# A change to a kernel

A Trainium2 kernel in raw Bass. Each change is traced through the code before it is run; then its result is given, and at the end why.

## The inputs

From the reference program:

~~~python
D_MODEL = 1024
BATCH = 1
SEQ = 256
DEPTH = 2
EPS = 1e-6
D_FF = -(-8 * D_MODEL // (3 * 256)) * 256
POOL_WINDOWS = (2, 4, 8, 16)
POOL_WIDTH = D_MODEL // 2
POOL_GROUP = POOL_WIDTH // len(POOL_WINDOWS)
HGRN_HEADS = 4
HGRN_DK = 128
HGRN_DV = (D_MODEL // 2) // HGRN_HEADS
HGRN_CHUNK = 64
HGRN_KW = HGRN_HEADS * HGRN_DK
HGRN_VW = HGRN_HEADS * HGRN_DV
HYB_IN = POOL_WIDTH + 2 * HGRN_KW + 2 * HGRN_VW
HYB_OUT = POOL_WIDTH + HGRN_VW
DIL_GROUPS = ((128, 1), (512, 4), (2048, 16))
ATT_HEADS_PER_GROUP = 8
ATT_HEAD_DIM = 64
ATT_GROUP_WIDTH = ATT_HEADS_PER_GROUP * ATT_HEAD_DIM
N_ATT_HEADS = len(DIL_GROUPS) * ATT_HEADS_PER_GROUP
ATT_QKV = 3 * len(DIL_GROUPS) * ATT_GROUP_WIDTH
ATT_OUT = ATT_GROUP_WIDTH
REL_BUCKETS = 32
REL_MAX_DIST = 2048
N_HYB = (DEPTH + 1) // 2
N_ATT = DEPTH // 2
D_MIX = D_MODEL
FOX_HEADS = 8
FOX_HEAD_DIM = 64
FOX_WIDTH = FOX_HEADS * FOX_HEAD_DIM
Q_BLOCK = 128
S5_WIDTH = D_MIX - FOX_WIDTH
S5_GROUP = 16
S5_STATE = 64
def setup_inputs(seed=0):
    out = dict(first_inputs(seed))
    for name, value in second_inputs(seed + 1).items():
        if name != "x":
            out[name + "_2"] = value
    return out
def setup_inputs(seed=0):
    import zlib
    import numpy as np
    out = dict(_drawn_inputs(seed))
    spreads = {}
    factors = {'s5_a_re_2': 64.0,
     's5_a_im_2': 33.464,
     's5_log_dt_2': 41.136,
     's5_b_re_2': 40.496,
     's5_b_im_2': 38.424,
     's5_c_re_2': 51.176,
     's5_c_im_2': 43.112,
     's5_b_glu_2': 52.529,
     'mlstm_conv_b_2': 27.375,
     'mlstm_i_bias_2': 36.987,
     'moe_b_group_2': 22.079,
     'moe_b_expert_2': 26.955}
    for name, (base, spread) in spreads.items():
        noise = np.random.default_rng([zlib.crc32(name.encode()), seed]).standard_normal(out[name].shape)
        drawn = base * np.exp(spread * noise) if base else spread * noise
        out[name] = jnp.asarray(drawn.astype(out[name].dtype))
    for name, factor in factors.items():
        out[name] = (out[name] * factor).astype(out[name].dtype)
    return out
~~~

## The kernel

This version passes the check below. Parts that the changes do not touch are left out, as marked.

~~~python
import math
from contextlib import ExitStack
import numpy as np
import concourse.bass as bass
from concourse import mybir
ALU = mybir.AluOpType
ACTF = mybir.ActivationFunctionType
F32 = mybir.dt.float32
F32R = mybir.dt.float32r
I32 = mybir.dt.int32
AX = mybir.AxisListType
P = 128
S = 256
D = 1024
# ... lines 15 to 18 left out
LOOK = 3
# ... lines 20 to 24 left out
DN_ALPHA = 4.0 ** 0.25
# ... lines 26 to 37 left out
    out, at = {}, 0
# ... lines 39 to 45 left out
def weight_plan():
# ... lines 47 to 52 left out
        for at, count in ranges:
# ... lines 54 to 64 left out
    def rows(name, count):
# ... lines 66 to 110 left out
PLAN, FIRST = weight_plan()
# ... lines 112 to 117 left out
STAGES = list(FIRST)
ADA_PARTS = [(0, 1), (0, 0), (1, 1), (1, 0), (0, 2), (2, 1), (2, 0), (1, 2), (3, 1), (3, 0), (2, 2), (3, 2)]
ROWS_LOADED = 12
def ada_plan():
    step, total, end = {}, {}, {}
    at = 1
    for p, rate in ((2, 1), (3, 2), (4, 2), (5, 1), (6, 1), (7, 1), (8, 1), (9, 1), (10, 1), (11, 1)):
# ... lines 125 to 131 left out
        last = at + 7 // rate
        if part == 2:
            last = max(last, FIRST[STAGES[n]] + ROWS_LOADED + 8)
        total[last + 1] = p
        end[last + (3 if p < 5 else 4)] = p
        at = last + (4 if p < 5 else 5)
    return step, total, end
ADA_STEP, ADA_TOTAL, ADA_END = ada_plan()
# ... lines 140 to 143 left out
def ada_places():
    piece = {x: n for n, xs in ADA_STEP.items() for x in xs}
    place, count, before, load = [], [], [], {}
    times, last = {}, {}
# ... lines 148 to 167 left out
        last[i] = x
    return place, count, before, load
ADA_PLACE, ADA_COUNT, ADA_BEFORE, ADA_LOAD = ada_places()
def raw_plan():
    place, count, before = [], [], []
    last, times, near, far = {}, {}, 0, 0
    for n, (_, kind, _, _, _) in enumerate(PLAN):
# ... lines 175 to 184 left out
        last[x] = n
# ... lines 186 to 189 left out
        self.sem, self.n = sem, 0
class Own:
    def __init__(self, e, sig):
        self.e, self.sig, self.last = e, sig, None
    def __call__(self, ins, sig=None):
        sig = sig or self.sig
        ins.then_inc(sig.sem, 1)
        sig.n += 1
        self.last = (sig.sem, sig.n)
        return self.last
    def frees(self, ins, u):
        sem, n = u.free
        ins.then_inc(sem, 1)
        self.last = (sem, n)
        return self.last
    def wait(self, at=None):
        sem, n = at or self.last
        self.e.wait_ge(sem, n)
class Use:
    def __init__(self, b, fill, free, before, piece):
        self.b, self.fill, self.free, self.before, self.piece = b, fill, free, before, piece
class Ring:
    def __init__(self, base, fill, free):
        self.base, self.fill, self.free = base, fill, free
        size = len(fill)
        self.i, self.filled, self.freed, self.prior, self.uses = 0, [0] * size, [0] * size, [None] * size, {}
    def take(self, tag, piece, k=1, fill=None, free=None):
# ... lines 217 to 219 left out
        before = []
# ... lines 221 to 223 left out
        last = b + k - 1
# ... lines 225 to 234 left out
        self.uses[tag] = u
        return u
def v3(ap, n):
    return ap.rearrange("p (a b) -> p a b", a=n)
def v4(ap, n, m):
    return ap.rearrange("p (a b c) -> p a b c", a=n, b=m)
def rep(ap, n):
    return ap.unsqueeze(1).to_broadcast([ap.shape[0], n, ap.shape[1]])
# ... lines 243 to 246 left out
        self.t, self.at, self.end = t, at, end
    def take(self, n):
        at = self.at
# ... lines 250 to 252 left out
def build(nc, a, out):
    ctx = ExitStack()
    with ctx:
        def sb(name, cols, dt=F32):
            return ctx.enter_context(nc.sbuf_tensor(name, [P, cols], dt))
# ... lines 258 to 263 left out
        def sig(name):
            return Sig(ctx.enter_context(nc.semaphore(name)))
        PSA = ctx.enter_context(nc.psum_tensor("PSA", [P, 2048], F32))
        PSB = ctx.enter_context(nc.psum_tensor("PSB", [P, 2048], F32))
        XT = sb("XT", 2048)
# ... lines 269 to 271 left out
        GH = sb("GH", 2048, F32R)
        GLF = plain("GLF", 2048)
        GL = sb("GL", 2048, F32R)
        ACC = sb("ACC", 1024)
        AD = sb("AD", 2048)
        T1R = rounded("T1R", 2048)
        T1 = sb("T1", 2048)
        T2R = rounded("T2R", 2048)
        T2 = sb("T2", 2048)
        RS = sb("RS", 1024)
        MC = sb("MC", 168)
        SM = sb("SM", 800)
# ... lines 284 to 296 left out
        s_hi, s_lo, s_used = sig("s_hi_made"), sig("s_lo_made"), sig("s_piece_used")
        s_adastep = sig("s_ada_step")
        s_act, s_dve, s_pool = sig("s_act_step"), sig("s_dve_step"), sig("s_pool_step")
        s_sq, s_t2, s_xl, s_diag, s_mu = (sig(f"s_{n}_made") for n in ("sq", "t2", "xl", "diag", "mu"))
        s_xn, s_v, s_y, s_upd, s_fin = (sig(f"s_{n}_made") for n in ("xn", "v", "y", "upd", "fin"))
        s_gh, s_gl = sig("s_gh_made"), sig("s_gl_made")
        ring = Ring(0, [sig(f"s_bank{i}_filled").sem for i in range(4)], [sig(f"s_bank{i}_free").sem for i in range(4)])
        pring = Ring(6, [sig(f"s_bank{i}_filled").sem for i in (6, 7)], [sig(f"s_bank{i}_free").sem for i in (6, 7)])
        def par(name, a0=0, n=None, p=P):
            at, w = PO[name]
            n = w - a0 if n is None else n
            return PR[0:p, at + a0:at + a0 + n]
        def cst(name, a0=0, n=None, p=P):
            at, w = CO[name]
            n = w - a0 if n is None else n
            return CT[0:p, at + a0:at + a0 + n]
        ident, onesd = cst("ident"), cst("onesd")
        xh, xl = v3(XH[:, :], 8), v3(XL[:, :], 8)
        gh, gl = v3(GH[:, :], 8), v3(GL[:, :], 8)
        t2 = v3(T2[:, :], 8)
        junk, diag = T2[:, :], v3(T2[:, 1792:2048], 2)
        post_row = (T1[:, 1536:2048], T2[:, 1536:2048])
        ln_g, ln_b = AD[:, 0:1024], AD[:, 1024:2048]
        csil, csil_d = SM[:, 8:16], SM[:, 0:8]
        st_post, st_pre, st_ln = (MC[:, 96 + 24 * i:120 + 24 * i] for i in range(3))
        def bank(b, lo=0, hi=512, p=P, p0=0):
            t = PSA if b < 4 else PSB
            o = (b % 4) * 512
            return t[p0:p0 + p, o + lo:o + hi]
        def quarter(t, b):
            return t[:, 512 * b:512 * b + 512]
# ... lines 328 to 336 left out
        ends = sorted(list(FIRST.values())[1:] + [len(PLAN)])
        def used(n):
            stage = sum(1 for x in ends if x <= n)
            if n + 1 in ends:
                return s_y.sem, 4 * (stage + 1)
            return s_used.sem, n + 1 - stage
        GLB, at = {}, 0
# ... lines 344 to 347 left out
        STAGE = {n: i for i, n in enumerate(FIRST)}
# ... lines 349 to 414 left out
        rl = v3(SM[:, 600:640], 2)
# ... lines 416 to 430 left out
        s_csil, s_dif, s_lev, s_sqh = (sig(f"s_{n}_made") for n in ("csil", "dif", "level", "sqh"))
        s_rh, s_yh, s_e0, s_gates = (sig(f"s_{n}_made") for n in ("rh", "yh", "e0", "gates"))
        s_ahyb, s_brows = sig("s_hyb_act"), sig("s_brow_made")
        s_neg, s_exp, s_val, s_td = (sig(f"s_{n}_made") for n in ("neg", "exp", "val", "td"))
        s_s5a, s_s5d, s_s5b, s_s5p = sig("s_s5_act"), sig("s_s5_dve"), sig("s_s5_blk"), sig("s_s5_pool")
        s_trig, s_ang, s_grot, s_ys = (sig(f"s_{n}_made") for n in ("trig", "ang", "grot", "ys"))
        s_rows = sig("s_headrows_made")
        s_lsa, s_lsd, s_cpos = sig("s_logsig_act"), sig("s_logsig_dve"), sig("s_cpos_made")
        s_glua, s_pad, s_conv, s_silu = (sig(f"s_{n}_made") for n in ("glua", "pad", "conv", "silu"))
        s_md, s_msb, s_mg, s_mh = (sig(f"s_{n}_made") for n in ("mdec", "msb", "mg", "mh"))
        s_rd, s_ra = sig("s_route_dve"), sig("s_route_act")
# ... lines 442 to 447 stand in the diff
            if stage == 0:
                return []
            return [(s_xn.sem, 4 * stage)] if stage <= 4 else [(s_v.sem, 4 * (stage - 4))]
        block = ctx.enter_context(nc.Block())
        @block.tensor
        def _(e):
            taken = [0]
            def mm(o, l, r, start, stop, skip=False):
                return e.matmul(o, l, r, start=start, stop=stop, skip_group_check=skip)
            def mm3(o, lh, ll, rh, rl, start, stop):
                e.matmul(o, lh, rh, start=start, stop=False, skip_group_check=True)
                e.matmul(o, lh, rl, start=False, stop=False, skip_group_check=True)
                return e.matmul(o, ll, rh, start=False, stop=stop, skip_group_check=True)
            def use(tag, k=1, of=ring, fill=None, free=None):
                u = of.take(tag, taken[0] - 1, k, fill, free)
                for sem, n in u.before:
                    e.wait_ge(sem, n)
                return u
# ... lines 466 to 483 left out
            def piece():
                n = taken[0]
                if n in ADA_TOTAL:
                    ada_total(ADA_TOTAL[n])
                taken[0] += 1
                e.wait_ge(s_lo.sem, n + 1)
                return n, hi_slot(n), lo_slot(n)
# ... lines 491 to 527 left out
            def tokens(tag):
                u = use(tag, fill=used(taken[0] + 1))
                u.piece = taken[0] + 1
                half_of_tokens(u, 0)
                half_of_tokens(u, 1)
            def down(i, made, first, last):
                n, h, l = piece()
                e.wait_ge(s_gl.sem, made)
                for b in range(4):
                    ts, fs = slice(b // 2 * P, b // 2 * P + P), slice(b % 2 * 512, b % 2 * 512 + 512)
                    t = mm3(bank(4 + b), gh[:, i, ts], gl[:, i, ts], h[:, fs], l[:, fs], first, last)
                    if last:
# ... lines 540 to 545 stand in the diff
                    o = j % each * 256
                    if o == 0:
                        u = use(("tp", st, j), free=(s_t2.sem, 8 * st + j + each))
                    if j % 4 == 0:
# ... lines 550 to 555 left out
            def pre(n):
                if n:
                    busy(17)
                into_features(STAGES[n], XT, (diag[:, 0, :], diag[:, 1, :]), [(s_diag.sem, 2 * n + 2)] * 2, 1 if n else 2)
            def wait_sums_read(stage):
                for sem, n in psb_free(stage):
                    e.wait_ge(sem, n)
# ... lines 563 to 568 stand in the diff
                for x in range(n):
                    t = e.transpose(bank(u.b + x // 4, (x % 4) * P, (x % 4) * P + P), src[:, x * P:(x + 1) * P], ident)
                t.then_inc(u.fill[0], 1)
            def turn_out(stage, src, tiles):
                us = [use((stage, "tf", f), free=(s_gl.sem, GLB[stage] + f // 2 + 1)) for f in range(0, 4, 2)]
                for m in range(2):
                    e.wait_ge(s_ot.sem, tiles + m + 1)
                    for f in range(4):
                        u = us[f // 2]
                        t = e.transpose(bank(u.b, f % 2 * 256 + m * P, f % 2 * 256 + m * P + P),
                                        src[:, m * 512 + f * P:m * 512 + (f + 1) * P], ident)
# ... lines 580 to 662 left out
            u = use("rb", 2, free=(s_yh.sem, 1))
# ... lines 664 to 672 left out
            def gated(stage, n, aside):
                for i in range(n + 1):
# ... lines 675 to 679 left out
                    if i:
                        if i == 1:
                            aside(-1)
                            wait_sums_read(STAGE[stage])
# ... lines 684 to 729 left out
            wait_sums_read(STAGE["att"])
# ... lines 731 to 759 left out
            into_features("fox", XT, (ident, ident), [(s_xn.sem, 15), (s_xn.sem, 16)])
            u = use("fgate")
            e.wait_ge(s_foxg.sem, 16)
            for k in range(8):
                e.wait_ge(s_t2.sem, 8 * STAGE["fox"] + k + 1)
# ... lines 765 to 802 left out
            wait_sums_read(STAGE["fox"])
            e.wait_ge(s_rows.sem, 4)
            def fox_scores(i):
# ... lines 806 to 809 left out
                u = use(("fs", i), free=(s_exp.sem, 16 + i + 1))
# ... lines 811 to 846 left out
            for s in range(2):
                down(s, GLB["fox"] + 1, s == 0, False)
            us = [use(("glu", s)) for s in range(2)]
            e.wait_ge(s_glu.sem, 32)
            e.wait_ge(s_ys.sem, 1)
            gate_units(us, range(3))
            down(2, GLB["fox"] + 2, False, False)
            s5_out(3)
# ... lines 855 to 873 stand in the diff
                e.wait_ge(s_oh.sem, l + 1)
                mm(bank(u.b, 0, 4), onesd, r_oh[:, 0, :], True, False)
                mm(bank(u.b, 0, 4), onesd, r_oh[:, 1, :], False, True)
# ... lines 877 to 880 left out
            def gather(l, j):
                u = use((("moe", l), "in", j), 2, free=(s_xlj.sem, 2 * NJOB * l + 2 * j + 2))
                e.wait_ge(s_xp.sem, 2 * l + 2)
                e.wait_ge(s_pick.sem, 2 * NJOB * l + 2 * j + 2)
                for k in range(8):
                    for m in range(2):
                        t = mm(PSA[:, u.b * 512 + k * P:u.b * 512 + k * P + P], T1[:, m * 1024 + k * P:m * 1024 + k * P + P],
# ... lines 888 to 897 left out
            def moe(l):
# ... lines 899 to 911 left out
                def turn_product(i):
                    u = use((stage, "turned", i), free=(s_gl.sem, GLB[stage] + i + 1))
# ... lines 914 to 917 left out
                def expert_down(i):
                    j, x = divmod(i, 4)
                    if x == 0:
                        wait_sums_read(STAGE[stage])
                        if j >= 2:
                            e.wait_ge(s_eol.sem, 2 * NJOB * l + 2 * j - 2)
                    for kk in range(2):
                        n, h, lo = piece()
                        e.wait_ge(s_gl.sem, GLB[stage] + i + 1)
                        g = 2 * (i % 2) + kk
                        for half in range(2):
                            fs = slice(512 * half, 512 * half + 512)
                            t = mm3(bank(4 + 2 * (j % 2) + half), gh[:, g, 0:P], gl[:, g, 0:P], h[:, fs], lo[:, fs],
# ... lines 931 to 935 left out
                def put_back(j, low, made):
                    for b in range(4):
                        u = ring.uses[stage, "back", b]
                        e.wait_ge(made.sem, 2 * NJOB * l + 2 * j + b % 2 + 1)
                        t = mm(bank(u.b), eperm[j][:, b // 2 * P:b // 2 * P + P], quarter(eouts[j][low], b % 2),
# ... lines 941 to 947 stand in the diff
                busy(6)
                for i in range(NTURN + 1):
                    j, x = divmod(i, 4)
                    if i < NTURN:
                        u = use((stage, "gu", i), fill=used(taken[0] + 3))
                        u.piece = taken[0] + 3
# ... lines 954 to 966 left out
                    if i == NTURN:
                        for b in range(4):
                            use((stage, "back", b), fill=(s_y.sem, 4 * STAGE[stage] + b + 1),
                                free=(s_v.sem, 4 * (2 * l + 1) + b + 1))
# ... lines 971 to 982 left out
            u = use("mgate", free=(s_mg.sem, 2))
            e.wait_ge(s_mlsg.sem, 64)
            for k in range(8):
                e.wait_ge(s_t2.sem, 8 * STAGE["mls"] + k + 1)
                t = mm(bank(u.b, 0, 256, p=40), mls_gates(k), t2[:, k, :], k == 0, k == 7)
            t.then_inc(u.fill[0], 1)
            def mls_project(p, kind):
                if kind < 2:
                    features(("mqk", p, kind), "mls", free=(s_pad.sem, 4 * p + 2 * kind + 2))
# ... lines 992 to 1028 left out
            wait_sums_read(STAGE["mls"])
            for i in range(18):
# ... lines 1031 to 1036 left out
                if i < 12:
                    mls_project(i // 4 + 1, i % 4)
                elif i < 17:
                    busy(2)
# ... lines 1041 to 1051 stand in the diff
            A = Own(e, s_act)
            high, known = [0], [0]
            def act(o, i, f, bias=0.0, scale=1.0, accum=None):
                if accum is None:
                    return e.activation(o, i, f, bias=bias, scale=scale)
                return e.activation(o, i, f, bias=bias, scale=scale, accum_out=accum)
            def hi_to(n):
                while high[0] <= min(n, KNOWN[known[0]]):
                    m = high[0]
                    high[0] += 1
                    e.wait_ge(s_raw[RAW_PLACE[m]].sem, 16 * RAW_COUNT[m])
                    if m >= NSPLIT:
                        sem, k = used(m - NSPLIT)
                        e.wait_ge(sem, k)
                    A(e.copy(hi_slot(m), raw_slot(m)), s_hi)
            def filled(u):
                if u.piece >= 0:
                    hi_to(u.piece + LOOK)
                e.wait_ge(*u.fill)
            def stage_done(stage, j):
                hi_to(ends[STAGE[stage]] - 1 + LOOK)
                e.wait_ge(s_y.sem, 4 * STAGE[stage] + j + 1)
            def square(out, src, sum_, bias=0.0):
                A(act(out, src, ACTF.Square, bias=bias, scale=1.0 / 32.0, accum=sum_), s_sq)
# ... lines 1076 to 1081 left out
            def pre(n):
                for b in range(4):
                    if n:
                        e.wait_ge(s_xn.sem, 4 * (n - 1) + b + 1)
                    square(quarter(junk, b), quarter(XT, b), st_pre[:, b:b + 1])
                shift, sc = MC[:, n * 24:n * 24 + 8], MC[:, n * 24 + 8:n * 24 + 16]
                if n == 0:
                    hi_to(0)
                e.wait_ge(*(ring if n else pring).uses["ada", ADA_PARTS.index((n, 0))].free)
                for j in range(8):
                    if n == 0 and j == 4:
                        hi_to(1)
                    keep_features(n, j, sc[:, j:j + 1], shift[:, j:j + 1])
            def post(n, stage):
# ... lines 1096 to 1101 stand in the diff
                    e.wait_ge(s_mu.sem, 2 * k + m + 1)
                    square(junk[:, m * 1024:m * 1024 + 1024], XT[:, m * 1024:m * 1024 + 1024], st_ln[:, 8 + m:9 + m],
                           st_ln[:, 6 + m:7 + m])
                if k < 3:
                    for j in range(8):
                        keep_features(5 + k, j, par("lng", k * 8 + j, 1), par("lnb", k * 8 + j, 1))
            def keep_turned(i, n, dst, val):
# ... lines 1109 to 1113 left out
                e.copy(dst[:, 0:n * P], PSB[:, o:o + n * P]).then_inc(u.free[0], 1)
# ... lines 1115 to 1162 left out
            def gate(stage, i):
                u = ring.uses[stage, "g", i]
                filled(u)
                if i >= 2:
                    e.wait_ge(s_gl.sem, GLB[stage] + i - 1)
# ... lines 1168 to 1259 left out
            def keep_projected(name, half, dst):
                u = ring.uses[name, half]
                filled(u)
                if name in ("fq", "fk"):
                    for x in range(2):
                        here = slice(64 * x, 64 * x + 64)
                        t = act(dst[x][here, 2 * half:2 * half + 2, :], v3(bank(u.b, p=64, p0=64 * x), 2), ACTF.Copy,
                                scale=0.125 if name == "fq" else 1.0)
# ... lines 1268 to 1304 left out
            hi_to(FIRST["fox"] + 19)
            high_out("fox")
            hi_to(FIRST["fox"] + 20)
            e.wait_ge(*ring.uses["s5y", 2].free)
            A(act(YS[:, 0:3, :], YS[:, 0:3, :], ACTF.Gelu_apprx_tanh), s_ys)
            hi_to(FIRST["fox"] + 23)
            e.wait_ge(*ring.uses["s5y", 3].free)
            A(act(YS[:, 3, :], YS[:, 3, :], ACTF.Gelu_apprx_tanh), s_ys)
            for s in range(2):
                u = ring.uses["glu", s]
                filled(u)
                act(fqf[:, 2 * s, :], bank(u.b, 0, 256), ACTF.Sigmoid, bias=par("bglu", 2 * s, 1))
                A.frees(act(fqf[:, 2 * s + 1, :], bank(u.b, 256, 512), ACTF.Sigmoid, bias=par("bglu", 2 * s + 1, 1)), u)
# ... lines 1318 to 1324 stand in the diff
                    u = ring.uses[stage, "in", j]
                    filled(u)
                    for half in range(2):
                        A(e.copy(xh[:, 4 * half:4 * half + 4, j % 2 * P:j % 2 * P + P], v3(bank(u.b + half), 4)), s_xhj)
                def placed(j):
# ... lines 1330 to 1332 left out
                    A.frees(e.copy(ecount[j], bank(u.b, 256, 260)), u)
                def keep_sums(j):
                    n = FIRST[stage] + 24 * j + (27 if j < NJOB - 1 else 23)
                    hi_to(n + LOOK)
                    for half in range(2):
                        if half and j < NJOB - 1:
                            e.wait_ge(*used(n))
# ... lines 1340 to 1347 stand in the diff
                A(act(r_ex, r_g4, ACTF.Exp), s_ra)
                gathered(0)
                known[0] = l + 1
                hi_to(FIRST[stage])
                e.wait_ge(s_rx.sem, 2 * l + 2)
                A(act(r_p2, r_p2, ACTF.Exp), s_ra)
                for i in range(NTURN + 1):
                    j, x = divmod(i, 4)
                    if i:
# ... lines 1357 to 1359 left out
                        A(e.copy(gh[:, g:g + 2, 0:P], v3(bank(u.b, 0, 256), 2)), s_gh)
# ... lines 1361 to 1404 left out
            for i in range(17):
                if i < 16:
# ... lines 1407 to 1412 left out
                    A(act(mDb[i % 2][:, 0:n], bank(u.b, 256, 256 + n), ACTF.Exp,
                          bias=mnm[:, qt * 16 + h:qt * 16 + h + 1]), s_md)
# ... lines 1415 to 1419 left out
                    silus(i // 4 + 1)
                    open_gates(i // 4 + 1)
            for x in range(2):
# ... lines 1423 to 1429 stand in the diff
        def _(e):
            V = Own(e, s_dve)
            low, known = [0], [0]
            meanwhile, later = [], []
            def ts(o, i, s1, s2, op0, op1=None):
                if op1 is None:
                    return e.tensor_scalar(o, i, s1, None, op0)
                return e.tensor_scalar(o, i, s1, s2, op0, op1)
            def stt(o, i, s, j, op0, op1):
                return e.scalar_tensor_tensor(out=o, in0=i, scalar=s, in1=j, op0=op0, op1=op1)
            def tt(o, i, j, op):
                return e.tensor_tensor(o, i, j, op)
# ... lines 1442 to 1445 left out
            def lo_to(n):
                while low[0] <= min(n, KNOWN[known[0]]):
                    m = low[0]
                    low[0] += 1
                    e.wait_ge(s_hi.sem, m + 1)
                    V(tt(lo_slot(m), raw_slot(m), hi_slot(m).bitcast(F32), ALU.subtract), s_lo)
                    for x in ADA_STEP.get(m, ()):
                        ada_step(x)
                    if m in ADA_END:
                        ada_end(ADA_END[m])
                    for g in meanwhile:
                        next(g, None)
            def filled(u):
                if u.piece >= 0:
                    lo_to(u.piece + LOOK)
                e.wait_ge(*u.fill)
            def stage_done(stage, j):
                lo_to(ends[STAGE[stage]] - 2 + LOOK)
                e.wait_ge(s_y.sem, 4 * STAGE[stage] + j + 1)
# ... lines 1465 to 1491 left out
            def rsqrt(v, y, t, sig=None):
                c = math.sqrt(0.375)
                V.wait()
                V(ts(y.bitcast(I32), v.bitcast(I32), -0.5, RSQRT_SEED, ALU.mult, ALU.add))
                V.wait()
                V(tt(t, y, y, ALU.mult))
                V.wait()
                V(stt(t, t, c, v, ALU.mult, ALU.mult))
                V.wait()
                V(stt(t, t, -1.25 / c, t, ALU.add, ALU.mult))
                V.wait()
                V(stt(y, t, 1.875, y, ALU.add, ALU.mult))
                V.wait()
                V(tt(t, y, y, ALU.mult))
                V.wait()
                V(stt(t, t, -0.5, v, ALU.mult, ALU.mult))
                V.wait()
                V(stt(y, t, 1.5, y, ALU.add, ALU.mult), sig)
            def rms(st, made):
                v, y, t = st[:, 12:14], st[:, 14:16], st[:, 16:18]
                s = v3(st[:, 0:4], 2)
                e.wait_ge(s_sq.sem, made)
# ... lines 1514 to 1520 left out
            def split_features(st):
                at = [None] * 8
                for j in range(8 + 1):
                    if j < 8:
                        e.wait_ge(s_t2.sem, 8 * st + j + 1)
                        at[j] = V(e.tensor_copy(xh[:, j, :], t2[:, j, :]))
                    i = j - 1
                    if i >= 0:
                        V.wait(at[i])
                        V(tt(xl[:, i, :], t2[:, i, :], xh[:, i, :].bitcast(F32), ALU.subtract), s_xl)
# ... lines 1531 to 1535 left out
            def post(n, stage):
                V.wait()
                for b in range(4):
                    stage_done(stage, b)
                    e.wait_ge(s_sq.sem, 8 * n + 4 + b + 1)
                    V(tt(quarter(T1, b), bank(4 + b), quarter(RS, b % 2), ALU.mult))
                y = rms(st_post, 8 * n + 8)
                V.wait()
                for b in range(4):
                    V(stt(quarter(XT, b), quarter(T1, b), y[:, b // 2:b // 2 + 1], quarter(XT, b),
                          ALU.mult, ALU.add), s_xn)
                if n == 3:
                    lo_to(ends[n] - 1 + LOOK)
                    split_features(4)
            def normed(k, y):
                e.wait_ge(s_lnrow.sem, 32 * (k + 1))
                for m in range(2):
                    tile = slice(m * 1024, m * 1024 + 1024)
# ... lines 1554 to 1579 stand in the diff
                for m in range(2):
                    tile = slice(m * 1024, m * 1024 + 1024)
                    if k < 3:
                        V(ts(T1[:, tile], XT[:, tile], nmu[:, m:m + 1], None, ALU.add))
                    else:
                        V(stt(T1[:, tile], XT[:, tile], nmu[:, m:m + 1], ln_g, ALU.add, ALU.mult))
# ... lines 1586 to 1599 stand in the diff
                    V(stt(quarter(XT, b), quarter(T1, b), y[:, b // 2:b // 2 + 1], quarter(ln_b, b % 2),
                          ALU.mult, ALU.add), s_fin)
            def low_of(made, a_, b_, src):
                e.wait_ge(s_gh.sem, made)
                V(tt(gl[:, a_:b_, :], src, gh[:, a_:b_, :].bitcast(F32), ALU.subtract), s_gl)
            e.wait_ge(s_in.sem, 32)
            e.wait_ge(s_csil.sem, 1)
            V(ts(csil_d, csil, float(D), None, ALU.mult))
            V(tt(h_e0, par("lbl"), par("lbl"), ALU.subtract), s_e0)
# ... lines 1609 to 1964 left out
            lo_to(FIRST["fox"] + 19)
            low_out("fox")
            next(states, None)
            next(states, None)
            for n in range(FIRST["fox"] + 20, FIRST["fox"] + 23):
                next(states, None)
                lo_to(n)
            for _ in states:
                pass
            lo_to(FIRST["fox"] + 23)
            s5_skip(3)
            for s in range(2):
                lo_to(ring.uses["glu", s].piece + LOOK)
# ... lines 1978 to 1984 stand in the diff
                def onehot(o, x, top, sig=None):
                    V.wait()
                    V(tt(o, x, wide(top, 4), ALU.is_equal))
                    V.wait()
                    V(tt(o, o, rep(r_order, 2), ALU.mult))
                    V.wait()
                    V(red(r_m1, o, ALU.max))
                    V.wait()
                    V(tt(o, o, wide(r_m1, 4), ALU.is_equal), sig)
                for x in range(4):
# ... lines 1995 to 2008 stand in the diff
                V.wait()
                V(stt(r_c, bank(u.b, 0, 4), 128.5 / D, r_c1, ALU.is_ge, ALU.add))
                V.wait()
                V(scan(r_end, r_c, r_zero, ALU.add, ALU.add))
                V.wait()
                V(tt(r_le, rep(r_end, NJOB), wide(cst("tt", 0, NJOB), 4), ALU.is_le))
# ... lines 2015 to 2017 left out
                V.frees(stt(r_qq, rep(r_base, 2), float(P) / D, v3(bank(u.b, 4, 12), 2), ALU.mult, ALU.add), u)
                V.wait()
                V(ts(r_job, r_gam, 3.0, None, ALU.min), s_gam)
# ... lines 2021 to 2061 left out
            def pick(l, j):
                if j >= 2:
                    e.wait_ge(*ring.uses[("moe", l), "places", j - 2].fill)
# ... lines 2065 to 2082 left out
            def moe(l):
                stage = ("moe", l)
                route(l)
                for i in range(NTURN + 1):
                    j, x = divmod(i, 4)
                    if i:
                        u = ring.uses[stage, "turned", i - 1]
                        filled(u)
                        e.wait_ge(s_gh.sem, GLB[stage] + i)
# ... lines 2092 to 2157 left out
            for i in range(16):
# ... lines 2159 to 2166 left out
                V.frees(e.scalar_tensor_tensor(out=sbf, in0=bank(u.b, 0, n), scalar=128.0 ** -0.5,
                                               in1=mDb[i % 2][:, 0:n], op0=ALU.mult, op1=ALU.mult,
                                               accum_out=mden[:, i:i + 1]), u)
# ... lines 2170 to 2177 left out
                V(ts(sbf, sbf, d, None, ALU.mult), s_msb)
# ... lines 2179 to 2181 left out
                if i < 12 and i % 4 == 2:
                    keep_values(i // 4 + 1)
                if i % 4 == 1 and i >= 5:
                    heads_out((i - 5) // 2)
# ... lines 2186 to 2192 stand in the diff
        def _(e):
            G = Own(e, s_pool)
            e.wait_ge(s_y.sem, 12)
            G(e.memset(blk, 0.0), s_s5p)
        @block.sync
        def _(e):
# ... lines 2199 to 2226 left out
            def load_ada(x):
# ... lines 2228 to 2235 left out
                elif i >= 22:
                    e.wait_ge(s_y.sem, 4)
                e.dma_start(ada_at[i], a["ada_w"][n // 2, n % 2][k * P:(k + 1) * P, part * 1024:(part + 1) * 1024]).then_inc(
                    s_ada[i].sem, 16)
            def row(dst, r, at, landed):
                n = dst.shape[1]
                e.dma_start(dst, a["rows"][r:r + 1, at:at + n].to_broadcast([P, n])).then_inc(landed.sem, 16)
# ... lines 2243 to 2247 left out
            def norm_rows(k):
                if k:
                    e.wait_ge(s_upd.sem, k)
# ... lines 2251 to 2259 left out
            for m in range(2):
                e.dma_start(XT[:, m * 1024:(m + 1) * 1024], a["x"][m * P:(m + 1) * P, :]).then_inc(s_x.sem, 16)
# ... lines 2262 to 2270 left out
            for n in range(len(PLAN)):
# ... lines 2272 to 2274 left out
                if n + NRAW == FIRST["ffn", 0] + 6:
                    e.wait_ge(s_y.sem, 4)
# ... lines 2277 to 2284 left out
                if n + NRAW == FIRST["fox"] - 8:
                    e.wait_ge(s_y.sem, 12)
# ... lines 2287 to 2301 left out
            for b in range(4):
                e.wait_ge(s_fin.sem, b + 1)
                e.dma_start(out[b // 2 * P:b // 2 * P + P, b % 2 * 512:b % 2 * 512 + 512], quarter(XT, b)).then_inc(
                    s_out.sem, 16)
            e.wait_ge(s_out.sem, 64)
def shape_constants():
# ... lines 2308 to 2310 left out
        at, n = CO[name]
# ... lines 2312 to 2315 left out
    hm = []
# ... lines 2317 to 2343 left out
def kernel(**inputs):
# ... lines 2345 to 2355 left out
        at, n = PO[name]
# ... lines 2357 to 2372 left out
    rb = np.concatenate([f["moe_b_group_2"], f["moe_b_expert_2"].reshape(2, 16)], 1).reshape(1, 40)
# ... lines 2374 to 2379 left out
    wr = np.concatenate([f["moe_w_group_2"].reshape(2, 8, P, 4),
# ... lines 2381 to 2383 left out
    at = AO["relb"][0]
    ax[0:32, at:at + 24] = f["rel_bias"]
    nc = bacc.Bacc("TRN2", target_bir_lowering=False, num_devices=1)
    rows = np.concatenate([f["ada_b"].reshape(4, 3, D)[:, 2], f["norm_post"].reshape(4, D),
# ... lines 2388 to 2397 left out
~~~

## The check

Each version is built for the chip and then run in the instruction-level simulator with its race detector on. The run must end, and the outputs must be finite and agree with the reference within bounds. A version can fail by a data race, a semaphore race, a deadlock, NaN or inf, wrong values, a read of memory that it has not written, or a refusal by the build. The simulator fills memory that was never written with NaN and refuses most reads of bytes that still belong to an earlier tile. The race detector takes semaphore waits and drains, with what follows from them, as order. Queue order serves between TensorE's matmuls and transposes, except in the row-tile case below; on another engine it does not order a compute instruction's write after an earlier compute instruction's read, whatever the distance. It also counts as data races, when nothing orders them, two engines on one PSUM bank and 32-partition quadrant, reads included; two matmuls from different row tiles of one tiling mode into one bank and quadrant; and two Pool instructions in which different Q7 cores both read or both write the same 16 partitions, the cores being counted from each operand's start partition. A wait on an engine's compute instruction covers its earlier compute instructions. Most reads of SBUF or PSUM bytes last written under another tensor's name are refused, padding included.

## Change 1, to the kernel above

~~~diff
--- before.py
+++ after.py
@@ -442,6 +442,7 @@
         s_s5r = sig("s_s5_read")
         s_ot, s_rx, s_glum, s_em = (sig(f"s_{n}_made") for n in ("ot", "route", "glum", "em"))
         s_eol = sig("s_eout_low_made")
+        s_ta, s_lg, s_upa = (sig(f"s_{n}_made") for n in ("first_t2", "logits", "first_upd"))
         s_oh, s_gam, s_pick, s_xhj, s_xlj = (sig(f"s_{n}_made") for n in ("onehot", "groups", "pick", "xhj", "xlj"))
         s_sil, s_acc, s_eout, s_xp = (sig(f"s_{n}_made") for n in ("sil", "acc", "eout", "xp"))
         def psb_free(stage):
@@ -540,6 +541,23 @@
                         t.then_inc(s_y.sem, 1)
                 if not last:
                     t.then_inc(s_used.sem, 1)
+            def down_by_tiles(rows, made, last):
+                ps = []
+                for m in range(2):
+                    ts = slice(m * P, m * P + P)
+                    for x, i in enumerate(rows):
+                        end = last and x == len(rows) - 1
+                        if m == 0:
+                            ps.append(piece())
+                            e.wait_ge(s_gl.sem, made[x])
+                        n, h, l = ps[x]
+                        for half in range(2):
+                            fs = slice(half * 512, half * 512 + 512)
+                            t = mm3(bank(4 + 2 * m + half), gh[:, i, ts], gl[:, i, ts], h[:, fs], l[:, fs], False, end)
+                            if end:
+                                t.then_inc(s_y.sem, 1)
+                        if m and not end:
+                            t.then_inc(s_used.sem, 1)
             def into_features(stage, src, by, ready, each=1):
                 st = STAGE[stage]
                 for j in range(8):
@@ -563,6 +581,30 @@
             def layer_norm(k):
                 busy(9)
                 into_features(STAGES[5 + k], T1, (diag[:, 0, :], diag[:, 1, :]), [(s_diag.sem, 8 + 2 * k + 2)] * 2)
+            def layer_norm_and_logits(k):
+                l = k // 2
+                st = STAGE["moe", l]
+                wr = v3(par("wr", l * 160, 160), 8)
+                for m in range(2):
+                    for j in range(0, 8, 2):
+                        u = use(("tp", st, m, j), free=(s_t2.sem, 8 * st + j + 2) if m else (s_ta.sem, 8 * l + j + 2))
+                        if j == 0:
+                            e.wait_ge(s_diag.sem, 8 + 2 * k + m + 1)
+                        for x in range(2):
+                            at = m * 1024 + (j + x) * P
+                            t = mm(bank(u.b, x * P, x * P + P), T1[:, at:at + P], diag[:, m, :], True, True)
+                        t.then_inc(u.fill[0], 1)
+                    if m == 0:
+                        e.wait_ge(s_v.sem, 4 * k + 2)
+                        for _ in range(4):
+                            mm(bank(5, 0, 256), ident, cst("hm", 0, 256), True, True)
+                    for j in range(8):
+                        if m:
+                            e.wait_ge(s_t2.sem, 8 * st + j + 1)
+                        else:
+                            e.wait_ge(s_ta.sem, 8 * l + j + 1)
+                        t = mm(bank(4, m * 20, m * 20 + 20), t2[:, j, m * P:m * P + P], wr[:, j, :], j == 0, j == 7)
+                    t.then_inc(s_lg.sem, 1)
             def turn(i, src, n, made):
                 u = use(("pt", i), 1 if n <= 4 else 2, of=pring)
                 e.wait_ge(*made)
@@ -855,19 +897,8 @@
             down(3, GLB["fox"] + 2, False, False)
             e.wait_ge(s_ys.sem, 2)
             gate_units(us, [3])
-            for s in range(4, 8):
-                down(s, GLB["fox"] + 3 + (s - 4) // 2, False, s == 7)
-            layer_norm(0)
-            def route(l):
-                stage = ("moe", l)
-                wr = v3(par("wr", l * 160, 160), 8)
-                u = use((stage, "logits"))
-                for m in range(2):
-                    for k in range(8):
-                        if m == 0:
-                            e.wait_ge(s_t2.sem, 8 * STAGE[stage] + k + 1)
-                        t = mm(bank(u.b, m * 20, m * 20 + 20), t2[:, k, m * P:(m + 1) * P], wr[:, k, :], k == 0, k == 7)
-                t.then_inc(u.fill[0], 1)
+            down_by_tiles(range(4, 8), [GLB["fox"] + 3 + x // 2 for x in range(4)], True)
+            layer_norm_and_logits(0)
             def ranks(l):
                 busy(2)
                 u = use((("moe", l), "ranks"))
@@ -941,7 +972,6 @@
                                j == low == 0, low == 1 and j == NJOB - 1, skip=True)
                         if low and j == NJOB - 1:
                             t.then_inc(s_y.sem, 1)
-                route(l)
                 ranks(l)
                 busy(4)
                 gather(l, 0)
@@ -1041,11 +1071,12 @@
                 if 1 <= i <= 16:
                     turn(32 + i - 1, mSb[(i - 1) % 3], (i - 1) % 2 + 1, (s_msb.sem, i))
             busy(4)
-            for s in range(8):
+            for s in range(4):
                 if s == 0:
                     e.wait_ge(s_mh.sem, 4)
-                down(s, GLB["mls"] + s // 4 + 1, s == 0, s == 7)
-            layer_norm(2)
+                down(s, GLB["mls"] + 1, s == 0, False)
+            down_by_tiles(range(4, 8), [GLB["mls"] + 2] * 4, True)
+            layer_norm_and_logits(2)
             moe(1)
         @block.scalar
         def _(e):
@@ -1096,6 +1127,27 @@
                 for b in range(4):
                     stage_done(stage, b)
                     square(quarter(junk, b), bank(4 + b), st_post[:, b:b + 1])
+            def layer_norm_by_tiles(k):
+                hi_to(ends[4 + k] - 1 + LOOK)
+                l = k // 2
+                st = STAGE["moe", l]
+                def squares(m):
+                    e.wait_ge(s_mu.sem, 2 * k + m + 1)
+                    square(junk[:, m * 1024:m * 1024 + 1024], XT[:, m * 1024:m * 1024 + 1024], st_ln[:, 8 + m:9 + m],
+                           st_ln[:, 6 + m:7 + m])
+                def keep(m, j):
+                    u = ring.uses["tp", st, m, j - j % 2]
+                    filled(u)
+                    A(act(t2[:, j, m * P:m * P + P], bank(u.b, j % 2 * P, j % 2 * P + P), ACTF.Identity,
+                          bias=par("lnb", k * 8 + j, 1), scale=par("lng", k * 8 + j, 1)), s_t2 if m else s_ta)
+                squares(0)
+                for j in range(2):
+                    keep(0, j)
+                squares(1)
+                for j in range(2, 8):
+                    keep(0, j)
+                for j in range(8):
+                    keep(1, j)
             def layer_norm(k):
                 hi_to(ends[4 + k] - 1 + LOOK)
                 for m in range(2):
@@ -1318,7 +1370,7 @@
             for s in range(2):
                 e.wait_ge(s_glum.sem, s + 1)
                 A(e.copy(gh[:, 4 + 2 * s:6 + 2 * s, :], fqf[:, 2 * s:2 * s + 2, :]), s_gh)
-            layer_norm(0)
+            layer_norm_by_tiles(0)
             def moe(l):
                 stage = ("moe", l)
                 def gathered(j):
@@ -1340,8 +1392,11 @@
                         else:
                             e.wait_ge(s_acc.sem, (NJOB + 1) * l + j + half + 1)
                         A(e.copy(quarter(eouts[j][0], half), bank(4 + 2 * (j % 2) + half)), s_eout)
-                e.wait_ge(s_upd.sem, 2 * l + 1)
                 for m in range(2):
+                    if m:
+                        e.wait_ge(s_upd.sem, 2 * l + 1)
+                    else:
+                        e.wait_ge(s_upa.sem, 2 * l + 1)
                     tile = slice(m * 1024, m * 1024 + 1024)
                     A(e.copy(v3(T1[:, tile], 8), XT[:, tile].rearrange("p (q k) -> p k q", k=8)), s_xp)
                 e.wait_ge(s_rx.sem, 2 * l + 1)
@@ -1423,7 +1478,7 @@
                 hi_to(ends[STAGE["mls"]] - 8 - 1 + LOOK)
                 e.wait_ge(s_mh.sem, 2 * x + 2)
                 A(e.copy(gh[:, 4 * x:4 * x + 4, :], mog[:, 4 * x:4 * x + 4, :]), s_gh)
-            layer_norm(2)
+            layer_norm_by_tiles(2)
             moe(1)
             layer_norm(3)
         @block.vector
@@ -1554,26 +1609,53 @@
                     V(stt(XT[:, tile], T1[:, tile], y[:, m:m + 1], ln_g, ALU.mult, ALU.mult))
                     yield
                     V.wait()
-                    V(tt(XT[:, tile], XT[:, tile], ln_b, ALU.add), s_upd if m else None)
+                    V(tt(XT[:, tile], XT[:, tile], ln_b, ALU.add), s_upd if m else s_upa)
                     yield
+            def residual(k, b):
+                sums = st_ln[:, 0:4]
+                e.wait_ge(s_y.sem, 4 * (4 + k) + b + 1)
+                ps = bank(ring.uses[("moe", k // 2), "back", b].b if k % 2 else 4 + b)
+                V(e.scalar_tensor_tensor(out=quarter(XT, b), in0=quarter(XT, b), scalar=DN_ALPHA, in1=ps,
+                                         op0=ALU.mult, op1=ALU.add, accum_out=sums[:, b:b + 1]), s_v)
+            def mean(m):
+                sums, mu, nmu, scaled = st_ln[:, 0:4], st_ln[:, 4:6], st_ln[:, 10:12], st_ln[:, 6:8]
+                V.wait()
+                V(tt(mu[:, m:m + 1], sums[:, 2 * m:2 * m + 1], sums[:, 2 * m + 1:2 * m + 2], ALU.add))
+                V.wait()
+                V(ts(nmu[:, m:m + 1], mu[:, m:m + 1], -1.0 / D, None, ALU.mult))
+                V(ts(scaled[:, m:m + 1], mu[:, m:m + 1], -1.0 / (32.0 * D), None, ALU.mult), s_mu)
+            def layer_norm_by_tiles(k):
+                lo_to(ends[4 + k] - 1 + LOOK)
+                if k:
+                    e.wait_ge(s_upd.sem, k)
+                nmu, s = st_ln[:, 10:12], st_ln[:, 8:10]
+                v, y, t = st_ln[:, 12:14], st_ln[:, 14:16], st_ln[:, 16:18]
+                for m in range(2):
+                    residual(k, 2 * m)
+                    residual(k, 2 * m + 1)
+                    mean(m)
+                    V.wait()
+                    tile, at = slice(m * 1024, m * 1024 + 1024), slice(m, m + 1)
+                    V(ts(T1[:, tile], XT[:, tile], nmu[:, at], None, ALU.add))
+                    e.wait_ge(s_sq.sem, 32 + 2 * k + m + 1)
+                    V(ts(v[:, at], s[:, at], 1e-5, None, ALU.add))
+                    rsqrt(v[:, at], y[:, at], t[:, at])
+                    V.wait()
+                    V(ts(diag[:, m, :], ident, y[:, at], None, ALU.mult), s_diag)
+                rest = normed(k, y)
+                for _ in range(3):
+                    next(rest)
+                later.append(rest)
             def layer_norm(k):
                 lo_to(ends[4 + k] - 1 + LOOK)
                 if k:
                     e.wait_ge(s_upd.sem, k)
-                sums, mu, nmu, s = st_ln[:, 0:4], st_ln[:, 4:6], st_ln[:, 10:12], st_ln[:, 8:10]
-                scaled, v, y, t = st_ln[:, 6:8], st_ln[:, 12:14], st_ln[:, 14:16], st_ln[:, 16:18]
+                nmu, s = st_ln[:, 10:12], st_ln[:, 8:10]
+                v, y, t = st_ln[:, 12:14], st_ln[:, 14:16], st_ln[:, 16:18]
                 for b in range(4):
-                    e.wait_ge(s_y.sem, 4 * (4 + k) + b + 1)
-                    ps = bank(ring.uses[("moe", k // 2), "back", b].b if k % 2 else 4 + b)
-                    V(e.scalar_tensor_tensor(out=quarter(XT, b), in0=quarter(XT, b), scalar=DN_ALPHA, in1=ps,
-                                             op0=ALU.mult, op1=ALU.add, accum_out=sums[:, b:b + 1]), s_v)
+                    residual(k, b)
                     if b % 2:
-                        m = b // 2
-                        V.wait()
-                        V(tt(mu[:, m:m + 1], sums[:, b - 1:b], sums[:, b:b + 1], ALU.add))
-                        V.wait()
-                        V(ts(nmu[:, m:m + 1], mu[:, m:m + 1], -1.0 / D, None, ALU.mult))
-                        V(ts(scaled[:, m:m + 1], mu[:, m:m + 1], -1.0 / (32.0 * D), None, ALU.mult), s_mu)
+                        mean(b // 2)
                 V.wait()
                 if k == 3:
                     e.wait_ge(s_lnrow.sem, 32 * (k + 1))
@@ -1586,14 +1668,10 @@
                 e.wait_ge(s_sq.sem, 32 + 2 * k + 2)
                 V(ts(v, s, 1e-5, None, ALU.add))
                 rsqrt(v, y, t)
-                if k < 3:
+                if k == 1:
                     diagonals(y)
-                    if k == 1:
-                        split_features(5 + k)
-                        later.append(normed(k, y))
-                        return
-                    for _ in normed(k, y):
-                        pass
+                    split_features(5 + k)
+                    later.append(normed(k, y))
                     return
                 V.wait()
                 for b in range(4):
@@ -1978,7 +2056,7 @@
                 e.wait_ge(*ring.uses["glu", s].free)
                 V(tt(fqf[:, 2 * s:2 * s + 2, :], fqf[:, 2 * s:2 * s + 2, :], YS[:, 2 * s:2 * s + 2, :], ALU.mult), s_glum)
                 low_of(GLB["fox"] + 3 + s, 4 + 2 * s, 6 + 2 * s, fqf[:, 2 * s:2 * s + 2, :])
-            layer_norm(0)
+            layer_norm_by_tiles(0)
             def route(l):
                 rg = rl[:, :, 0:4]
                 re = rl[:, :, 4:20].rearrange("p m (g e) -> p m g e", g=4)
@@ -1995,14 +2073,15 @@
                     V(e.memset(r_order[:, x:x + 1], float(4 - x)))
                 V(e.memset(r_zero, 0.0))
                 V(ts(upper, cst("causal"), 0.0, 1.0 / D, ALU.is_lt, ALU.mult))
-                u = ring.uses[("moe", l), "logits"]
-                filled(u)
-                V.frees(tt(rl, v3(bank(u.b, 0, 40), 2), rep(par("rb", l * 20, 20), 2), ALU.add), u)
+                e.wait_ge(s_lg.sem, 2 * l + 2)
+                V(tt(rl, v3(bank(4, 0, 40), 2), rep(par("rb", l * 20, 20), 2), ALU.add))
                 V.wait()
                 V(red(r_mg, rg, ALU.max))
                 V.wait()
                 onehot(r_oh, rg, r_mg, s_oh)
                 V(tt(r_g4, rg, wide(r_mg, 4), ALU.subtract), s_rx)
+                for _ in later.pop():
+                    pass
                 u = ring.uses[("moe", l), "ranks"]
                 filled(u)
                 V(ts(r_c1, bank(u.b, 0, 4), 0.5 / D, None, ALU.is_ge))
@@ -2186,7 +2265,7 @@
             heads_out(6)
             for x in range(2):
                 low_of(GLB["mls"] + x + 1, 4 * x, 4 * x + 4, mog[:, 4 * x:4 * x + 4, :])
-            layer_norm(2)
+            layer_norm_by_tiles(2)
             moe(1)
             layer_norm(3)
         @block.gpsimd
~~~

### Trace

1. Hunks in order.
- a. New semaphores `s_ta`, `s_lg`, `s_upa`.
- b. TensorE `down_by_tiles`: the same matmuls into banks 4..7, tile m outermost; `s_y`, `s_used`, `s_gl`.
- c. TensorE `layer_norm_and_logits`: ring uses `("tp", st, m, j)`, filler matmuls into bank 5, logits into bank 4, `s_lg`.
- d. fox tail calls b and c; TensorE `route` and its ring use `"logits"` go; `route(l)` leaves `moe`.
- e. mls tail likewise with k=2.
- f. ScalarE `layer_norm_by_tiles`: `squares` into `junk`, `keep` into `t2`.
- g. ScalarE `moe`: copy XT to T1 waits `s_upa` for m=0.
- h. VectorE: `normed` raises `s_upa`; `residual`, `mean`, `layer_norm_by_tiles`; `layer_norm` loses the branch for k=0, 2.
- i. VectorE `route` reads bank 4 after `s_lg`, and drains `later.pop()`.

2. Counts in `down_by_tiles`, rows 4..7, last true. m=0 takes four pieces, x=3 raises `s_y` twice (banks 4, 5). m=1 raises `s_used` for x=0..2 and `s_y` twice at x=3 (banks 6, 7). Totals are 3 and 4, as in `down`, and bank order 4, 5, 6, 7 matches `residual`'s b. All matmuls have start false and add onto groups opened by earlier `down(..., s == 0)`. Can four held pieces starve the split ring? With last piece N, `hi_to` for N waits `used(N - NSPLIT)`; NSPLIT below 4 would block. NSPLIT is left out; the printed `use(..., fill=used(taken[0] + 3))` and `LOOK = 3` decide nothing here, so this stays open.

3. Semaphore totals. `s_ta`: 8 per call, waits `8 * l + j + 1` and `+ 2` reach 8 for l=0 and 16 for l=1. `s_t2`: 8 per call from m=1, base `8 * st`, as before. `s_lg`: two per call, wait `2 * l + 2` is 2, then 4. `s_diag`: two per call, waits `8 + 2 * k + m + 1` give 9, 10 for k=0 and 13, 14 for k=2; the old wait `8 + 2 * k + 2` shows two per layer. `s_upa`: one per `normed`, so 1, 2, 3 for k=0, 1, 2, against waits `2 * l + 1` = 1, 3. `s_sq`: two per call, 33, 34 for k=0. All agree.

4. Cycle check across engines. ScalarE order: `squares(0)`, `keep(0,0)`, `keep(0,1)`, `squares(1)`, the rest. `keep(0,0)` needs the fill, which needs `s_diag` 9, which needs `s_sq` 33 from `squares(0)`. `squares(1)` needs `s_mu` 2 from `mean(1)`, which needs only `s_y` 4*4+4, raised before c starts. TensorE logits for m=0 wait `s_ta` 3..8, behind `squares(1)`, which does not depend on TensorE's later work. `normed` runs three steps: two for m=0 (raising `s_upa`), one for m=1; `s_upd` comes in `route` after `s_lg`. The first `s_rx` increment precedes it, and ScalarE's wait on `s_upd` blocks nothing that `s_lg` needs. No cycle appears in the printed lines. Whether `later` is empty or popped elsewhere is left out.

5. Aliasing in T2. `t2 = v3(T2[:, :], 8)`, `junk = T2[:, :]`, `diag = v3(T2[:, 1792:2048], 2)`. So `t2[:, j, mP:mP+P]` is T2 columns 256j+128m onward; `diag[:, 0]` is 1792..1919, equal to `t2[:, 7, 0:128]`, and `diag[:, 1]` is 1920..2047, equal to `t2[:, 7, 128:256]`.
- `squares(0)` writes columns 0..1023, then `keep(0,0)` and `keep(0,1)` write 0..127 and 256..383; the order runs `s_sq` 33, `s_diag` 9, fill.
- `squares(1)` writes `junk[:, 1024:2048]`, which holds `diag[:, 0, :]` at 1792..1919.

6. Does `squares(1)` destroy `diag[:, 0, :]` while it is live? VectorE writes it at `V(ts(diag[:, m, :], ident, y[:, at], None, ALU.mult), s_diag)` for m=0, reaching `s_diag` 9. TensorE reads it in all four groups j=0, 2, 4, 6: `mm(bank(u.b, x * P, ...), T1[:, at:at + P], diag[:, m, :], True, True)`. ScalarE before `squares(1)` has waited on:
- `filled(u)` for `("tp", st, 0, 0)` only, since `j - j % 2` is 0 for both j=0 and j=1; this covers the two matmuls of group 0 and earlier TensorE work;
- `s_mu` at `2 * k + 2`, raised by VectorE in `mean(1)`, which follows `s_y` waits, `V.wait()` and the diag write, but no wait on the transposing matmuls;
- inside `filled`, `hi_to(u.piece + LOOK)`: `u.piece` is `taken[0] - 1`, and its waits are `s_raw` and `used(m - NSPLIT)` for pieces of this stage or earlier, all issued before c.

None of these follows groups j=2, 4, 6. The ScalarE write to 1792..1919 and the TensorE reads of those bytes in six matmuls have no order in either direction: those matmuls wait only on `u.before` frees and `s_diag` 9. The frees of the groups' ring slots belong to earlier uses; four groups fill a ring of four, so none waits on `s_ta` of this call. Overview skill page statement: the Trainium skill, "Trainium Architecture — The Big Picture", says engines run independently and unsynchronised access to the same memory is a hazard. This is a write against reads with nothing between, first at k=0. The old order had both squares done (`s_sq` `32 + 2 * k + 2`) before `diagonals(y)`, and that wait is what kept it safe; the new m=0 diagonal waits only for 33.

7. Other T2 overlaps. `keep(0,7)` overwrites `diag[:, 0]` after the fill of group 6, the last reader. `diag[:, 1]` is written after `s_sq` 34, so after `squares(1)`; `keep(1,7)` follows the fill of m=1 group 6. `keep(0,4..7)` write inside `squares(1)`'s range on the same engine, write after write, with fills that do not follow `squares(1)`; that is a second, lesser suspicion on the same bytes.

8. PSUM. Bank 5 filler and bank 4 logits wait `e.wait_ge(s_v.sem, 4 * k + 2)`: for k=0, 2 covers residual b=0, 1; for k=2, 10 does the same, since `s_v` counts 4 per layer. Logits m=1 with start true clears bits in bank 4 but, by the Trainium skill, "PSUM — Partial Sum Buffer", not data, so columns 0..19 survive. VectorE reads after `s_lg`. Does the next writer of bank 4 wait for that read? `expert_down` follows `gather`, which waits `s_pick`, raised by VectorE after the read. The old free semaphore went with the removed use, consistently on both engines. The body of `busy` is left out.

9. T1 and XT. VectorE writes `T1` tile 1 while TensorE reads tile 0: disjoint. ScalarE's copy into T1 tile 0 follows `keep(1,7)`, so all transposes are done, and `s_upa` covers `normed`'s read of T1. `normed` rewrites XT tile 0 after `s_sq` 34. `normed(k-1)` reading `y` is covered by `s_upd` k. Operands in `layer_norm_and_logits` are fp32 SBUF into PSUM, shapes 128 by 128, 256 and 20, all legal; no memory grows.

10. Weighing. The fault of steps 5 and 6 is unordered on every schedule and is met in `layer_norm_by_tiles(0)`. A deadlock through NSPLIT would come slightly earlier but rests on unseen lines. Wrong values from a clobbered diagonal depend on timing and come after the detector's report. The forecast is a data race on T2 columns 1792..1919 between ScalarE `squares(1)` and TensorE's reads of `diag[:, 0, :]`.

Verdict before the run: it fails with a data race (chance of passing: 6 in 100).

### Result

The version failed with a data race.

~~~text
RaceCondition: Single-core race (core 0)
WRITE(T2) without proper synchronization with prior op READ(T2) which is PE instruction #5417, but this WRITE is only synchronized with PE instructions through #5411.
Prior Instruction I-6237 :  PE Matmult out=[dt.float32@PSA_set+128:[[2048, 128], [1, 128]]] in=[dt.float32@T2_set+1792:[[2048, 128], [1, 128]], dt.float32@T1_set+896:[[2048, 128], [1, 128]]] start_tensor_calc=True stop_tensor_calc=True tile_size=(128, 128) tile_position=(0, 0)  update:S[s_bank0_filled]++1
Current Instruction I-12330 : ACT Activation wait:S[s_mu_made]>=2 out=[dt.float32@T2_set+1024:[[2048, 128], [1, 1024]], dt.float32@MC_set+153:[[168, 128], [1, 1]]] in=[dt.float32@XT_set+1024:[[2048, 128], [1, 1024]], dt.float32@MC_set+151:[[168, 128], [1, 1]], 0.03125, 0] func=ActivationFunctionType.Square  update:S[s_sq_made]++1
~~~

## Trying a fix

Steps 5 and 6 found this fault. The WRITE is `squares(1)`, waiting `s_mu` 2, over T2 1024..2047; the READ is group j=6, x=1 (T1 offset 896, T2 offset 1792). PE #5411 ends group 0, and #5417 ends group 6 six matmuls later.

~~~diff
--- before.py
+++ after.py
@@ -1144,5 +1144,7 @@
                 for j in range(2):
                     keep(0, j)
+                filled(ring.uses["tp", st, 0, 6])
                 squares(1)
+                A.wait()
                 for j in range(2, 8):
                     keep(0, j)
~~~

The fill of group 6 follows all eight transposing matmuls of tile 0, so `squares(1)` comes after every read of the first diagonal. Those four groups take the four ring banks and need no free from this call, so no cycle arises. `A.wait()` orders `keep(0, 4)` to `keep(0, 7)` after the scratch write beneath them, the doubt of step 7. Both layers use this function. The remaining risk is a second fault in left-out lines, such as the split ring or `later`. Chance of passing: 69 in 100.

The patched version passed the check.

The run confirms the patch in the simulator; it was not run on a chip. It cures the fault: the diagonal's last reader now completes before its bytes are overwritten. It gives up the overlap of `squares(1)` with groups 2, 4 and 6. Whether `A.wait()` was needed was not tested alone. A mend with more overlap may be to write each tile's squares into `t2[:, :, m * P:m * P + P]`, not run.

## Why change 1 failed

The rule comes from the check: a write after another engine's read needs an order that follows from semaphore waits or drains. Before the change, VectorE made both diagonals only after both squares, so no discarded square could land on one.

A chip is exposed too: the Trainium skill, "Trainium Architecture — The Big Picture", says engines are ordered only by semaphores, so an early `squares(1)` would hand the matmuls squares in place of the diagonal (not run).

The trace in hindsight. Steps 5 and 6 decided it. One clause of step 4 is false: `mean(1)` does not need only `s_y`, since VectorE first passes `e.wait_ge(s_sq.sem, 32 + 2 * k + m + 1)` for m=0. `squares(0)` raises that count before `squares(1)`, so the finding of no cycle stands.

Step 2 left NSPLIT open; the patched version keeps `down_by_tiles` and passes, so the split ring does not block in the simulator. Step 6's claim about `hi_to` also rested on left-out lines; the message agrees with it. The doubts of step 4 about `later` and of step 8 about `busy` rested on left-out lines too, and the patched version shows no fault there.

Step 7's second suspicion, `keep(0,4..7)` over the range of `squares(1)`, is closed in the patched version by `A.wait()`. Whether it would have been reported without that wait was not run.

To carry over. When a whole-tensor step is split into per-tile steps that interleave, list every view that shares bytes with a discard output such as `junk`. Check that each later tile's discard write is ordered, directly or through other waits, after the last reader of what the earlier tile placed there.
